# A change to a kernel

A Trainium2 kernel in Tile for eight cores. Each change is traced through the code before it is run; then its result is given, and at the end why.

## The inputs

From the reference program:

~~~python
D_MODEL = 1024
BATCH = 1
SEQ = 256
DEPTH = 1
CHUNK = 64
MIX_W = D_MODEL
POOL_W = MIX_W // 2
CONV_W = MIX_W - POOL_W
POOL_WINDOWS = (2, 4, 8, 16)
N_POOL_GROUPS = len(POOL_WINDOWS)
POOL_GROUP_W = POOL_W // N_POOL_GROUPS
N_CONV_GROUPS = 4
CONV_K = 3
IN_PROJ_W = POOL_W + 3 * CONV_W
MEM_LEN = 256
N_XHEADS = 4
XHEAD_DIM = D_MODEL // N_XHEADS
N_EXPERTS = 32
TOP_K = 4
D_FF = D_MODEL
SWIGLU_LIMIT = 7.0
SWIGLU_ALPHA = 1.702
EXPERT_BLOCK = 256
RMS_EPS = 1e-5
kernel_name = "hybrid_pool_conv_xattn_moe_encoder"
_drawn_inputs = setup_float32
def setup_float32(seed: int = 0) -> dict:
    key = jax.random.key(0)
    ks = jax.random.split(key, 24)
    f32 = jnp.float32
    nrm = lambda k, shape, scale: jax.random.normal(k, shape, f32) * scale
    gain = lambda k, shape: 1.0 + 0.05 * jax.random.normal(k, shape, f32)
    L = DEPTH
    return {
        "x": jax.random.normal(ks[0], (BATCH, SEQ, D_MODEL), f32),
        "mem": jax.random.normal(ks[1], (BATCH, MEM_LEN, D_MODEL), f32),
        "g_mix": gain(ks[2], (L, D_MODEL)),
        "w_in": nrm(ks[3], (L, D_MODEL, IN_PROJ_W), D_MODEL ** -0.5),
        "w_pool": nrm(ks[4], (L, N_POOL_GROUPS, POOL_GROUP_W, POOL_GROUP_W), POOL_GROUP_W ** -0.5),
        "pool_scale": 1.0 + 0.1 * jax.random.normal(ks[5], (L, POOL_W), f32),
        "conv_w": nrm(ks[6], (L, CONV_K, CONV_W), CONV_K ** -0.5),
        "w_out": nrm(ks[7], (L, MIX_W, D_MODEL), MIX_W ** -0.5),
        "g_xattn": gain(ks[8], (L, D_MODEL)),
        "g_mem": gain(ks[9], (L, D_MODEL)),
        "w_q": nrm(ks[10], (L, D_MODEL, D_MODEL), D_MODEL ** -0.5),
        "w_k": nrm(ks[11], (L, D_MODEL, D_MODEL), D_MODEL ** -0.5),
        "w_v": nrm(ks[12], (L, D_MODEL, D_MODEL), D_MODEL ** -0.5),
        "w_o": nrm(ks[13], (L, D_MODEL, D_MODEL), D_MODEL ** -0.5),
        "g_moe": gain(ks[14], (L, D_MODEL)),
        "w_router": nrm(ks[15], (L, D_MODEL, N_EXPERTS), D_MODEL ** -0.5),
        "b_router": nrm(ks[16], (L, N_EXPERTS), 0.01),
        "w_gate_up": nrm(ks[17], (L, N_EXPERTS, D_MODEL, 2 * D_FF), D_MODEL ** -0.5),
        "b_gate_up": nrm(ks[18], (L, N_EXPERTS, 2 * D_FF), 0.01),
        "w_down": nrm(ks[19], (L, N_EXPERTS, D_FF, D_MODEL), D_FF ** -0.5),
        "b_down": nrm(ks[20], (L, N_EXPERTS, D_MODEL), 0.01),
        "g_final": gain(ks[21], (D_MODEL,)),
    }
def setup_float32(seed=0):
    import zlib
    import numpy as np
    out = dict(_drawn_inputs(seed))
    spreads = {}
    factors = {'g_xattn': 3.219,
     'g_mem': 4.112,
     'b_gate_up': 35.745,
     'b_down': 40.721,
     'g_moe': 2.812,
     'b_router': 7.214}
    for name, (base, spread) in spreads.items():
        noise = np.random.default_rng([zlib.crc32(name.encode()), seed]).standard_normal(out[name].shape)
        drawn = base * np.exp(spread * noise) if base else spread * noise
        out[name] = __import__('jax').numpy.asarray(drawn.astype(out[name].dtype))
    for name, factor in factors.items():
        out[name] = (out[name] * factor).astype(out[name].dtype)
    return out
def setup_inputs():
    return {k: jnp.asarray(v).astype(jnp.bfloat16) for k, v in setup_float32(0).items()}
~~~

## The kernel

This version passes the check below. Parts that the changes do not touch are left out, as marked.

~~~python
import concourse.bass as bass
import concourse.tile as tile
from concourse import mybir
BF = mybir.dt.bfloat16
F16 = mybir.dt.float16
F32 = mybir.dt.float32
I32 = mybir.dt.int32
ALU = mybir.AluOpType
ACTF = mybir.ActivationFunctionType
AX = mybir.AxisListType
ET = mybir.EngineType
EPS = 1e-5
CAP = 64
OV = CAP
DEPTH = 4
RING = 28
A8 = ("core_a", "core_b", "hbm")
A4 = ("core_a", "core_b")
def input_shard_spec():
    return {
        "w_pool": (None, A4, "hbm", None),
        "pool_scale": (None, A4),
# ... lines 23 to 31 left out
def kernel(tc, ins, outs):
    nc = tc.nc
    out = outs[0]
    PE, DVE, ACT, POOL, SP = nc.tensor, nc.vector, nc.scalar, nc.gpsimd, nc.sync
    pid_sp = SP.partition_id()
    pid_v = DVE.partition_id()
    groups = [list(range(8))]
    def bc(ap, dim, n):
        a = ap.unsqueeze(dim)
        shape = list(a.shape)
        shape[dim] = n
        return a.broadcast_to(shape)
# ... lines 44 to 49 left out
    ):
        def big(shape=(128, 512), dt=F32, name="big"):
            return ps.tile(list(shape), dt, name=name, tag="big", bufs=2)
        def res(shape=(128, 512), dt=F32, name="res"):
            return ps.tile(list(shape), dt, name=name, tag="res", bufs=2)
        def misc(shape=(128, 512), dt=F32, name="misc"):
            return ps.tile(list(shape), dt, name=name, tag="misc", bufs=2)
        def gu(shape=(128, 512), dt=F32, name="gu"):
            return ps.tile(list(shape), dt, name=name, tag="gu", bufs=2)
        def slot():
            return ring.tile([128, 2048], BF, name="w")
        rowi = kp.tile([128, 256], F32, name="rowi")
        coli = kp.tile([128, 1], F32, name="coli")
        pi = kp.tile([128, 1], I32, name="pi")
        veca = kp.tile([32, 128], BF, name="veca")
        vecb = kp.tile([64, 128], BF, name="vecb")
        wtab = kp.tile([128, 8], F32, name="wtab")
        negh = kp.tile([128, 2], F32, name="negh")
# ... lines 68 to 70 left out
        for tt in range(2):
# ... lines 72 to 87 left out
        wpl = kp.tile([128, 128], BF, name="wpl")
        POOL.dma_start(out=wpl[0:64, :], in_=ins["w_pool"][0, 0])
        POOL.dma_start(out=wpl[64:128, :], in_=ins["w_pool"][0, 0])
        POOL.dma_start(out=vecb[16:24, :], in_=ins["g_mem"][0].rearrange("(r c) -> r c", c=128))
        POOL.dma_start(out=vecb[24:32, :], in_=ins["g_moe"][0].rearrange("(r c) -> r c", c=128))
# ... lines 93 to 96 left out
        mem = slot()[:].rearrange("p (a d) -> p a d", a=2)
        for tt in range(2):
# ... lines 99 to 107 left out
        gxa = kp.tile([128, 1024], BF, name="gxa")
        grow = kp.tile([1, 1024], BF, name="grow")
        SP.dma_start(out=grow[:], in_=ins["g_xattn"][0:1, :])
        wr = kp.tile([128, 8, 32], BF, name="wr")
        POOL.dma_start(out=wr[:], in_=ins["w_router"][0].rearrange("(k p) n -> p k n", p=128))
        brt = kp.tile([32, 32], BF, name="brt")
        POOL.dma_start(out=brt[:], in_=bc(ins["b_router"][0, :], 0, 32))
        bgu = kp.tile([128, 2048], BF, name="bgu")
        res_r = kp.tile([96, 1024], BF, name="res_r")
        res_l = kp.tile([96, 32], BF, name="res_l")
        gfin = kp.tile([32, 1024], BF, name="gfin")
        POOL.dma_start(out=res_r[64:96, :], in_=ins["b_down"][0])
        POOL.dma_start(out=gfin[:], in_=bc(ins["g_final"][:], 0, 32))
        T1 = kp.tile([128, 8, 2, 256], BF, name="T1")
        T2 = kp.tile([128, 8, 2, 256], BF, name="T2")
        pb_ = kp.tile([128, 4096], BF, name="partb")
        rb_ = kp.tile([128, 4096], BF, name="recvb")
        ab_ = kp.tile([128, 2112], BF, name="gathb")
# ... lines 126 to 131 left out
        recv5 = [rb_[:, h * 1024:(h + 1) * 1024].rearrange("p (a d) -> p a d", a=2) for h in range(2)]
        hn3a = ab_[:, 0:2112].rearrange("p (a d) -> p a d", a=2)
        fin = rb_[:, 2048:4096].rearrange("p (a d) -> p a d", a=2)
        recv6 = rb_[:, 0:2048].rearrange("p (a d) -> p a d", a=2)
        fin2 = ab_[:, 0:2048].rearrange("p (a d) -> p a d", a=2)
        hn2r = kp.tile([128, 2048], BF, name="hn2r")
        outs_ = hn2r[0:32, 0:1024]
        hn3s = hn2r[0:32, 0:1056]
        ident = kp.tile([128, 128], BF, name="ident")
        identf = kp.tile([128, 128], F32, name="identf")
        identh = kp.tile([128, 128], F16, name="identh")
        band = kp.tile([128, 2, 256], BF, name="band")
        inv = kp.tile([128, 256], F32, name="inv")
        pidf = kp.tile([128, 1], F32, name="pidf")
        winf = kp.tile([128, 1], F32, name="winf")
        gTa = kp.tile([128, 32], F32, name="gTa")
        gT = kp.tile([128, 64], F32, name="gT")
        sel = kp.tile([128, 2, 128], BF, name="sel")
        selx = kp.tile([128, 2, 128], BF, name="selx")
        sel3 = kp.tile([128, 128], BF, name="sel3")
        tri = kp.tile([128, 128], BF, name="tri")
        ones = kp.tile([128, 128], BF, name="ones")
        onef = kp.tile([128, 128], F32, name="onef")
        esel = kp.tile([128, 4, CAP], BF, name="esel")
        wrf = kp.tile([128, 8, 32], F32, name="wrf")
        brf = kp.tile([32, 32], F32, name="brf")
        zero = kp.tile([128, 32], BF, name="zero")
        DVE.memset(zero[:], 0.0)
        DVE.memset(ones[:], 1.0)
        DVE.memset(negh[:], -0.5)
        DVE.tensor_scalar(ident[:], rowi[:, 0:128], coli[:, 0:1], None, ALU.is_equal)
        DVE.tensor_copy(identf[:], ident[:])
        DVE.tensor_copy(pidf[:], rowi[:, bass.ds(pid_v, 1)])
        DVE.tensor_copy(winf[:], wtab[:, bass.ds(pid_v, 1)])
        cnt = wk.tile([128, 256], F32, name="cnt", tag="kb", bufs=10)
        DVE.tensor_scalar(cnt[:, 0:128], rowi[:, 0:128], 1.0, winf[:, 0:1], ALU.add, ALU.min)
        dd = wk.tile([128, 256], F32, name="dd", tag="kb", bufs=10)
        m2 = wk.tile([128, 256], F32, name="m2", tag="kb", bufs=10)
        DVE.tensor_scalar(dd[:, 0:144], rowi[:, 0:144], coli[:, 0:1], None, ALU.subtract)
        DVE.tensor_scalar(m2[:, 0:144], dd[:, 0:144], 0.0, None, ALU.is_ge)
        DVE.scalar_tensor_tensor(m2[:, 0:144], dd[:, 0:144], winf[:, 0:1], m2[:, 0:144], ALU.is_lt, ALU.mult)
        m1 = wk.tile([128, 128], F32, name="m1", tag="kb", bufs=10)
        DVE.memset(band[:, 0, 144:256], 0.0)
        DVE.tensor_copy(band[:, 0, 128:144], m2[:, 128:144])
        def row_square(src, ss, tt):
            jk = wk.tile([128, 1024], BF, name="jk")
            ACT.activation(jk[:], src[:, tt, :], ACTF.Square, accum_out=ss[:, tt:tt + 1])
        def rows_finish(ss, name):
            ms = wk.tile([128, 2], F32, name=name + "_ms")
            POOL.tensor_scalar(ms[:], ss[:], 1.0 / 1024, EPS, ALU.mult, ALU.add)
            r = wk.tile([128, 2], F32, name=name + "_r")
            POOL.tensor_tensor(r[:], ms[:], negh[:], ALU.pow)
            return r
        def raw_transpose(src):
            pts = [(big, misc)[h % 2]((128, 2, 256), BF, name="pt") for h in range(4)]
            for kt in range(8):
                for tt in range(2):
                    PE.transpose(pts[kt % 4][:, kt // 4, tt * 128:(tt + 1) * 128], src[:, tt, kt * 128:(kt + 1) * 128], ident[:])
            return pts
        def gained(pts, gain, dst, between=None):
            for kt in range(8):
                p = pts[kt % 4][:, kt // 4, :]
                g = gain[:, kt:kt + 1]
                ACT.activation(dst[:, kt, 0, :], p, ACTF.Copy, scale=g)
                DVE.scalar_tensor_tensor(dst[:, kt, 1, :], p, g, dst[:, kt, 0, :], ALU.mult, ALU.subtract)
                if kt == 3 and between is not None:
                    between()
        def warm(n, f=misc, into=None):
            src = T1[:, 7:8, :, :].rearrange("p a h t -> p (a h t)")
            if into is None:
                pw = f(name="pwarm")
                for _ in range(n):
                    PE.matmul(pw[:], ident[:], src, start=True, stop=True)
            else:
                for _ in range(n):
                    PE.matmul(into, zero[:], src, start=False, stop=False, skip_group_check=True)
        DVE.scalar_tensor_tensor(m1[:], dd[:, 0:128], 0.0, cnt[:, 0:128], ALU.is_equal, ALU.mult)
        DVE.tensor_tensor(band[:, 0, 0:128], m2[:, 0:128], m1[:], ALU.subtract)
        pva = gu((128, 32), BF, name="pva")
        PE.transpose(pva[:], veca[:], ident[0:32, 0:32])
        DVE.tensor_copy(gTa[:], pva[:])
        xpt = raw_transpose(x)
        xss = wk.tile([128, 2], F32, name="x_ss")
        row_square(x, xss, 0)
        DVE.scalar_tensor_tensor(band[:, 1, 128:256], dd[:, 0:128], 0.0, winf[:, 0:1].broadcast_to([128, 128]), ALU.is_equal, ALU.mult)
        DVE.tensor_tensor(band[:, 1, 128:256], m2[:, 0:128], band[:, 1, 128:256], ALU.subtract)
        DVE.reciprocal(inv[:, 0:16], cnt[:, 0:16])
        DVE.tensor_scalar(inv[:, 16:256], rowi[:, 16:256], 0.0, inv[:, 15:16], ALU.mult, ALU.add)
        gained(xpt, gTa, T1[:], between=lambda: row_square(x, xss, 1))
        rx = rows_finish(xss, "x")
        pin = [gu((128, 256), name="pin") for _ in range(2)]
        for kt in range(8):
            for hl in range(2):
                for tt in range(2):
                    PE.matmul(pin[tt][:], T1[:, kt, hl, tt * 128:(tt + 1) * 128], wi[:, kt, :],
                              start=kt == 0 and hl == 0, stop=kt == 7 and hl == 1)
        pvb = misc((128, 64), BF, name="pvb")
        PE.transpose(pvb[:], vecb[:], ident[0:64, 0:64])
        DVE.tensor_copy(gT[:], pvb[:])
        DVE.tensor_scalar(gT[:, 24:32], gT[:, 24:32], 32.0, None, ALU.mult)
        POOL.tensor_copy(woc[64:128, :], woc[0:64, :])
        uu = wk.tile([128, 2, 2, 64], BF, name="u")
        zg = wk.tile([128, 2, 128], F32, name="zg", tag="kb", bufs=10)
        gcs = wk.tile([128, 2, 64], F32, name="gcs")
        for tt in range(2):
            r = rx[:, tt:tt + 1]
            ACT.activation(uu[:, tt, 0, :], pin[tt][:, 0:64], ACTF.Copy, scale=r)
            DVE.scalar_tensor_tensor(uu[:, tt, 1, :], pin[tt][:, 0:64], r, uu[:, tt, 0, :], ALU.mult, ALU.subtract)
        for tt in range(2):
            r = rx[:, tt:tt + 1]
            ACT.activation(gcs[:, tt, :], pin[tt][:, 128:192], ACTF.Copy, scale=r)
            ACT.activation(zg[:, tt, 64:128], pin[tt][:, 64:128], ACTF.Copy, scale=r)
            DVE.scalar_tensor_tensor(zg[:, tt, 0:64], pin[tt][:, 192:256], r, gcs[:, tt, :], ALU.mult, ALU.mult)
        warm(8)
        pd = misc((64, 256), name="pd")
        for hl in range(2):
            PE.matmul(pd[:], uu[:, 0, hl, :], band[:, 0, :], start=hl == 0, stop=False)
        for hl in range(2):
            PE.matmul(pd[:, 128:256], uu[:, 1, hl, :], band[:, 1, 128:256], start=False, stop=hl == 1)
        pz = big((128, 256), name="pz")
        for tt in range(2):
            PE.transpose(pz[:, tt * 128:(tt + 1) * 128], zg[:, tt, :], identf[:])
        d2 = wk.tile([128, 256], BF, name="d2")
        ACT.copy(d2[0:64, :], pd[:])
        DVE.tensor_tensor(d2[64:128, :], pd[:], d2[0:64, :], ALU.subtract)
        pp = misc((128, 256), name="pp")
        PE.matmul(pp[:], wpl[:], d2[:], start=True, stop=True)
        warm(4, gu)
        zc = wk.tile([64, 256], F32, name="zc", tag="kb", bufs=10)
        ACT.activation(zc[:], pz[0:64, :], ACTF.Copy, scale=gT[0:64, 35:36])
        gbT = wk.tile([64, 256], F32, name="gbT", tag="kb", bufs=10)
        ACT.copy(gbT[:], pz[64:128, :])
        ypf = wk.tile([128, 256], F32, name="ypf", tag="kb", bufs=10)
        yp = wk.tile([128, 2, 256], BF, name="yp", tag="kb", bufs=10)
        DVE.scalar_tensor_tensor(ypf[:], pp[:], gT[:, 32:33], inv[:], ALU.mult, ALU.mult)
        ACT.copy(yp[:, 0, :], ypf[:])
        DVE.scalar_tensor_tensor(zc[:, 1:256], pz[0:64, 0:255], gT[0:64, 34:35], zc[:, 1:256], ALU.mult, ALU.add)
        DVE.scalar_tensor_tensor(zc[:, 2:256], pz[0:64, 0:254], gT[0:64, 33:34], zc[:, 2:256], ALU.mult, ALU.add)
        DVE.tensor_tensor(yp[:, 1, :], ypf[:], yp[:, 0, :], ALU.subtract)
        DVE.tensor_tensor(zc[:], zc[:], gbT[:], ALU.mult)
        yc = wk.tile([128, 256], BF, name="yc")
# ... lines 273 to 275 left out
        for tt in range(2):
            ts_ = slice(tt * 128, (tt + 1) * 128)
            for h in range(2):
                pb = (big, gu)[tt](name="pb")
                hs = slice(h * 512, (h + 1) * 512)
                PE.matmul(pb[:], yp[:, 0, ts_], wop[:, hs], start=True, stop=False)
                PE.matmul(pb[:], yp[:, 1, ts_], wop[:, hs], start=False, stop=False)
                pbs.append((pb, ts_, hs))
        for pb, ts_, hs in pbs:
            PE.matmul(pb[:], yc[:, ts_], woc[:, hs], start=False, stop=True)
        for i, (pb, ts_, hs) in enumerate(pbs):
            tt, h = i // 2, i % 2
            hi = part1[:, tt, h * 512:(h + 1) * 512]
            lo = part1[:, tt, 1024 + h * 512:1024 + (h + 1) * 512]
            ACT.copy(hi, pb[:])
            DVE.tensor_tensor(lo, pb[:], hi, ALU.subtract)
        p16 = wk.tile([128, 2], I32, name="p16")
        pm16 = wk.tile([128, 2], F32, name="pm16")
        pxo = wk.tile([128, 1], F32, name="pxo")
        DVE.tensor_single_scalar(p16[:, 0:1], pi[:], 15, ALU.bitwise_and)
        DVE.tensor_single_scalar(p16[:, 1:2], pi[:], 31, ALU.bitwise_and)
        DVE.tensor_copy(pm16[:], p16[:])
        DVE.scalar_tensor_tensor(pxo[:], pidf[:], -16.0, coli[:], ALU.mult, ALU.add)
        row16 = rowi[:, 0:16]
        for m in (sel, selx):
            DVE.memset(m[:], 0.0)
        for t in range(2):
            for m, c in ((selx, pxo[:, 0:1]), (sel, pm16[:, 0:1])):
                o = m[:, t, :].rearrange("p (g a t) -> p g a t", a=2, t=16)[:, :, t, :]
                DVE.tensor_scalar(o, bc(row16, 1, 4), c, None, ALU.is_equal)
        DVE.tensor_scalar(sel3[:].rearrange("p (g t) -> p g t", t=32), bc(rowi[:, 0:32], 1, 4), pm16[:, 1:2], None, ALU.is_equal)
        for h in range(2):
            pgx = misc(name="pgx")
            PE.matmul(pgx[:], ones[0:1, :], grow[:, h * 512:(h + 1) * 512], start=True, stop=True)
            DVE.tensor_scalar(gxa[:, h * 512:(h + 1) * 512], pgx[:], 32.0, None, ALU.mult)
        DVE.tensor_copy(identh[:], ident[:])
        hist = []
        def load_chunk(e, i):
            t = slot()
            for a in range(2):
                if i < 8:
                    src = ins["w_gate_up"][0, e, i * 128:(i + 1) * 128, a * 1024:(a + 1) * 1024]
                elif e < 3:
                    src = ins["w_down"][0, e, (i - 8) * 256 + a * 128:(i - 8) * 256 + (a + 1) * 128, :]
                else:
                    dh, r = (i - 8) // 2, ((i - 8) % 2) * 512 + a * 256
                    src = ins["w_down"][0, e, r:r + 256, dh * 512:(dh + 1) * 512].rearrange("(k p) d -> p k d", p=128)
                o = t[:, a * 1024:(a + 1) * 1024]
                if e == 3 and i >= 8:
                    o = o.rearrange("p (k d) -> p k d", k=2)
                d = SP.dma_start(out=o, in_=src)
                if len(hist) >= DEPTH:
                    tc.add_manual_dep(d.ins, hist[-DEPTH].ins.name,
                                      mybir.DependencyInfo(mybir.DependencyClass.Sync, mybir.DependencyReason.DATA),
                                      reason="load depth")
                hist.append(d)
            return t
        A2A = "R (S t) a d -> S (R t) a d"
        AG = "R (a t) d -> S (R t) a d"
        with tc.collective(replica_groups=groups, sems=9, shared_outs=[rb_[:], ab_[:]]) as cc:
            s1, s2, s3, s4, s5, s6, s7, s8, s9 = cc.sems
            def a2a(dst, src, sem, pat=A2A, buf=None):
                n = cc.remote_dma_broadcast_einops(dst, src, remote_sem=sem, rearrange=pat, sizes={"t": 16})
                cc.wait_inc(sem, n, acquire=[(rb_ if buf is None else buf)[:]])
            def ag(dst, src, sem):
                n = cc.remote_dma_broadcast_einops(dst, src, remote_sem=sem, repeat=AG, sizes={"t": 16})
                cc.wait_inc(sem, n, acquire=[dst])
            a2a(recv1, part1, s1)
            POOL.memset(onef[:], 1.0)
            mpt = raw_transpose(mem)
            mss = wk.tile([128, 2], F32, name="m_ss")
            pr = [res(name="pr") for _ in range(2)]
            for h in range(2):
                for tt in range(2):
                    PE.matmul(pr[h][:], selx[:, tt, :], x[:, tt, h * 512:(h + 1) * 512], start=tt == 0, stop=False,
                              skip_group_check=True)
            gained(mpt, gT[:, 16:24], T2[:])
            kT = kp.tile([128, 2, 2, 256], BF, name="kT")
            vv = kp.tile([128, 2, 256], F16, name="vv")
            pks = [gu((128, 256), name="pk") for _ in range(2)]
            pvs = [big((128, 256), name="pvv") for _ in range(2)]
            for i in range(4):
                kt, hl = i // 2, i % 2
                for dt_ in range(2):
                    PE.matmul(pks[dt_][:], wkk[:, kt, dt_ * 128:(dt_ + 1) * 128], T2[:, kt, hl, :], start=i == 0, stop=False)
            row_square(mem, mss, 0)
            row_square(mem, mss, 1)
            rm = rows_finish(mss, "m")
            def rows_square(pr, n, name):
                ss = [wk.tile([128, 1], F32, name=name + "_ss%d" % h) for h in range(2)]
                for h in range(2):
                    jk = wk.tile([128, 512], BF, name="jkq", tag="kb", bufs=10)
                    ACT.activation(jk[0:n, :], pr[h][0:n, :], ACTF.Square, accum_out=ss[h][0:n, :])
                ms = wk.tile([128, 1], F32, name=name + "_ms")
                DVE.tensor_scalar(ms[0:n, :], ss[0][0:n, :], ss[1][0:n, 0:1], 1024 * EPS, ALU.add, ALU.add)
                r = wk.tile([128, 1], F32, name=name + "_r")
                POOL.tensor_tensor(r[0:n, :], ms[0:n, :], negh[0:n, 0:1], ALU.pow)
                return r
            for h in range(2):
                for i in range(4):
                    tt, hl = i // 2, i % 2
                    c = hl * 1024 + h * 512
                    PE.matmul(pr[h][:], sel[:, tt, :], recv1[:, tt, c:c + 512], start=False, stop=i == 3,
                              skip_group_check=True)
            dgs = []
            for tt in range(2):
                dg = wk.tile([128, 128], F32, name="dg", bufs=2)
                DVE.tensor_scalar(dg[:], identf[:], rm[:, tt:tt + 1], None, ALU.mult)
                dgs.append(dg)
            for i in range(4, 16):
                kt, hl = i // 2, i % 2
                for dt_ in range(2):
                    PE.matmul(pks[dt_][:], wkk[:, kt, dt_ * 128:(dt_ + 1) * 128], T2[:, kt, hl, :], start=False, stop=i == 15)
            prb = misc((128, 256), name="prb")
            for tt in range(2):
                PE.matmul(prb[:, tt * 128:(tt + 1) * 128], onef[:], dgs[tt][:], start=True, stop=True)
# ... lines 392 to 396 left out
            hgt = wk.tile([128, 2, 512], F32, name="hg")
# ... lines 398 to 406 left out
            rmb = wk.tile([128, 256], F32, name="rmb", tag="kb", bufs=10)
            DVE.tensor_copy(rmb[:], prb[:])
            kfs = []
            for dt_ in range(2):
                kf = wk.tile([128, 256], F32, name="kf", tag="kb", bufs=10)
# ... lines 412 to 419 left out
            qT = kp.tile([128, 2, 2, 128], BF, name="qT")
# ... lines 421 to 443 left out
            nm = wk.tile([128, 1], F32, name="nm")
            sm = wk.tile([128, 1], F32, name="sm")
            rs = wk.tile([128, 1], F32, name="rs")
            DVE.tensor_reduce(nm[:], psc[:], AX.X, ALU.max, negate=True)
            pe_ = wk.tile([128, 256], F16, name="pe")
# ... lines 449 to 452 left out
            pT = kp.tile([128, 2, 128], F16, name="pT")
# ... lines 454 to 459 left out
            oT = wk.tile([128, 2, 128], F16, name="oT")
# ... lines 461 to 480 left out
            DVE.tensor_scalar(gfin[:], gfin[:], 32.0, None, ALU.mult)
            def bias_gate_up(e, pgu):
                for o, dst in zip((0, 1024), pgu):
                    for ft in range(8):
                        PE.matmul(dst[:, ft * CAP:(ft + 1) * CAP], bgu[:, o + ft * 128:o + (ft + 1) * 128], esel[:, e, :],
                                  start=ft == 0, stop=False, skip_group_check=True)
            for h in range(2):
                PE.matmul(pr[h][:], sel3[:], recv3[:, h * 512:(h + 1) * 512], start=False, stop=True, skip_group_check=True)
            h2 = wk.tile([32, 1024], F32, name="h2")
# ... lines 490 to 502 left out
            bias_gate_up(0, pgu0)
            warm(13, big)
            lg = wk.tile([32, 32], F32, name="lg")
            DVE.scalar_tensor_tensor(lg[:], pl[:], r2[:, 0:1], brf[:], ALU.mult, ALU.add)
            m8 = wk.tile([32, 8], F32, name="m8")
            DVE.max(m8[:], lg[:])
            nm0 = wk.tile([32, 1], F32, name="nm0")
            DVE.tensor_scalar(nm0[:], m8[:, 0:1], -1.0, None, ALU.mult)
            ex = wk.tile([32, 32], F32, name="ex")
            ACT.activation(ex[:], lg[:], ACTF.Exp, bias=nm0[:, 0:1])
            em = wk.tile([32, 32], F32, name="em")
            es = wk.tile([32, 1], F32, name="es")
            DVE.scalar_tensor_tensor(em[:], lg[:], m8[:, 3:4], ex[:], ALU.is_ge, ALU.mult, accum_out=es[:])
            er = wk.tile([32, 1], F32, name="er")
            DVE.reciprocal(er[:], es[:])
            DVE.tensor_scalar(hn3s[:, 1024:1056], em[:], er[:, 0:1], None, ALU.mult)
            ag(hn3a, hn3s, s4)
            pgt = misc((32, 32), BF, name="pgt")
            PE.transpose(pgt[:], hn3s[:, 1024:1056], ident[0:32, 0:32])
            DVE.tensor_copy(res_l[64:96, :], pgt[:])
            POOL.tensor_copy(res_l[0:64, :], sel3[0:64, 0:32])
            ACT.copy(res_r[0:32, :], h2[:])
            POOL.tensor_tensor(res_r[32:64, :], h2[:], res_r[0:32, :], ALU.subtract)
            extra = T2[:].rearrange("p k h t -> p (k h t)")[:, 2048:4096].rearrange("p (a d) -> p a d", a=2)
            myg = wk.tile([128, 2, 4], F32, name="myg")
            DVE.tensor_copy(myg[:], hn3a[:, :, bass.ds(pid_v * 4 + 1024, 4)])
            msk = wk.tile([128, 2, 4], BF, name="msk")
            DVE.tensor_scalar(msk[:], myg[:], 0.0, None, ALU.is_gt)
            ppos = misc((128, 2, 4), name="ppos")
            PE.matmul(ppos[:, 0, :], tri[:], msk[:, 0, :], start=True, stop=True)
            PE.matmul(ppos[:, 1, :], ones[:], msk[:, 0, :], start=True, stop=False)
            PE.matmul(ppos[:, 1, :], tri[:], msk[:, 1, :], start=False, stop=True)
            pos = wk.tile([128, 2, 4], F32, name="pos")
            DVE.tensor_scalar(pos[:], msk[:], -1024.0, 1024.0, ALU.mult, ALU.add)
            DVE.tensor_tensor(pos[:], pos[:], ppos[:], ALU.add)
            mska = wk.tile([128, 2, 32], BF, name="mska")
            pct = big((128, 32), name="pct")
            mxf = wk.tile([128, 1], F32, name="mxf")
            mxi = wk.tile([128, 1], I32, name="mxi")
            P = wk.tile([128, 2, 4, CAP], BF, name="P", tag="kb", bufs=10)
            for tt in range(2):
                DVE.tensor_tensor(P[:, tt, :, :], bc(rowi[:, 0:CAP], 1, 4),
                                  bc(pos[:, tt, :], 2, CAP), ALU.is_equal)
            xg = T2[:].rearrange("p k h t -> p (k h t)")[:, 0:2048].rearrange("p (k e c) -> p k e c", k=8, e=4)
            for k2 in range(4):
                px = (big, misc)[k2 % 2]((128, 2, 4 * CAP), name="px")
                for kk in range(2):
                    kt = k2 * 2 + kk
                    for tt in range(2):
                        PE.matmul(px[:, kk, :], hn3a[:, tt, kt * 128:(kt + 1) * 128],
                                  P[:, tt, :, :].rearrange("p e c -> p (e c)"),
                                  start=tt == 0, stop=tt == 1)
                for kk in range(2):
# ... lines 556 to 558 left out
                    if kk == 0:
                        DVE.tensor_scalar(o, px[:, kk, :], g, None, ALU.mult)
                    else:
                        ACT.activation(o, px[:, kk, :], ACTF.Copy, scale=g)
            GT = kp.tile([128, 4, 2, 128], BF, name="GT")[:]
            pG = misc((128, 4, 2, 128), BF, name="pG")
            Pgs = []
            for tt in range(2):
                Pg = wk.tile([128, 4, 2, CAP], BF, name="Pg", tag="kb", bufs=10)
                for dup in range(2):
                    DVE.tensor_tensor(Pg[:, :, dup, :], P[:, tt, :, :], bc(myg[:, tt, :], 2, CAP), ALU.mult)
                Pgs.append(Pg)
            def gate_transposes():
                for tt in range(2):
                    for e in range(4):
                        PE.transpose(pG[:, e, tt, :], Pgs[tt][:, e, :, :].rearrange("p a c -> p (a c)"), ident[:])
                DVE.tensor_copy(GT, pG[:])
            gus = T1[:].rearrange("p k h t -> p (k h t)").bitcast(F32)
# ... lines 577 to 580 left out
            def overflow(e):
# ... lines 582 to 588 left out
                G2 = wk.tile([hn, 2, 2, 128], BF, name="G2", tag="kb", bufs=10)
# ... lines 590 to 602 left out
                for ft in range(8):
# ... lines 604 to 609 left out
                    for s_ in range(2):
# ... lines 611 to 613 left out
                        for kt in range(8):
                            PE.matmul(p[:], blk[:, s_, kt, :], xg2[:, kt, :], start=False, stop=kt == 7)
                        ps2.append(p)
                    DVE.tensor_scalar(gl[:, 0:n], ps2[0][:], 7.0, None, ALU.min)
                    ACT.activation(sg[:, 0:n], gl[:, 0:n], ACTF.Silu, scale=1.702)
                    DVE.tensor_scalar(ul[:, 0:n], ps2[1][:], 7.0, -7.0, ALU.min, ALU.max)
                    DVE.scalar_tensor_tensor(av2[:, ft, :], ul[:, 0:n], 1.0, sg[:, 0:n], ALU.add, ALU.mult)
                for dh in range(2):
                    ds_ = slice(dh * 512, (dh + 1) * 512)
                    py2 = [misc(name="py2") for _ in range(2)]
                    for r in range(2):
                        wd = wsc.rearrange("p (k d) -> p k d", k=4)
                        POOL.dma_start(out=wd, in_=ins["w_down"][0, e, r * 512:(r + 1) * 512, ds_].rearrange("(k p) d -> p k d", p=128))
                        for k4 in range(4):
                            ft = r * 4 + k4
# ... lines 629 to 631 left out
                    for b in range(2):
                        y = wk.tile([hn, 512], BF, name="ys2", tag="kb", bufs=10)
                        ACT.activation(y[:], py2[b][0:hn, :], ACTF.Copy, scale=1 / 1.702)
                        ys2.append(y)
                    for tt in range(2):
                        p = big(name="pe2")
                        for b in range(2):
                            PE.matmul(p[:], G2[:, b, tt, :], ys2[b][:], start=b == 0, stop=b == 1)
                        DVE.tensor_tensor(extra[:, tt, ds_], extra[:, tt, ds_], p[:], ALU.add)
            def gate_up(e):
                w = wts[e]
                if e == 0:
                    pg, pu = pgu0
                else:
                    pg, pu = gu(name="pg"), gu(name="pu")
                    bias_gate_up(e, (pg, pu))
                for kt in range(8):
                    for o, dst in ((0, pg), (1024, pu)):
                        for ft in range(8):
                            PE.matmul(dst[:, ft * CAP:(ft + 1) * CAP], w[kt][:, o + ft * 128:o + (ft + 1) * 128],
                                      xg[:, kt, e, :], start=False, stop=kt == 7, skip_group_check=True)
                    if e == 3 and kt > 4:
                        warm(2)
                av = act[e] = wk.tile([128, 8, CAP], BF, name="av", tag="kb", bufs=10)
                av_ = av[:].rearrange("p f c -> p (f c)")
                for hf in range(2):
                    c = slice(hf * 256, (hf + 1) * 256)
                    DVE.tensor_scalar(gl[:, c], pg[:, c], 7.0, None, ALU.min)
                    ACT.activation(sg[:, c], gl[:, c], ACTF.Silu, scale=1.702)
                    DVE.tensor_scalar(ul[:, c], pu[:, c], 7.0, -7.0, ALU.min, ALU.max)
                    DVE.scalar_tensor_tensor(av_[:, c], ul[:, c], 1.0, sg[:, c], ALU.add, ALU.mult)
            def down(e):
                w, av = wts[e], act[e]
                py = misc((128, 512), name="py")
                for ft in range(8):
                    for dh in range(2):
                        PE.matmul(py[dh * 64:(dh + 1) * 64, :], av[:, ft, :],
                                  w[8 + ft // 2][:, (ft % 2) * 1024 + dh * 512:(ft % 2) * 1024 + (dh + 1) * 512],
                                  start=ft == 0, stop=ft == 7, tile_position=(0, dh * 64))
                ysb = wk.tile([128, 512], BF, name="ysb", tag="kb", bufs=10)
                DVE.tensor_scalar(ysb[:, 0:256], py[:, 0:256], 1 / 1.702, None, ALU.mult)
                ACT.activation(ysb[:, 256:512], py[:, 256:512], ACTF.Copy, scale=1 / 1.702)
                def combine():
                    if not acc:
                        acc.extend([f(name="acc") for _ in range(2)] for f in (res, big))
                    for tt in range(2):
                        for dh in range(2):
                            PE.matmul(acc[tt][dh][:], GT[dh * 64:(dh + 1) * 64, e, tt, :], ysb[dh * 64:(dh + 1) * 64, :],
                                      start=e == 0, stop=False, tile_position=(dh * 64, 0), skip_group_check=True)
                return combine
            ys3 = [wk.tile([128, 512], BF, name="ysb", tag="kb", bufs=10) for _ in range(2)]
            py3 = []
            def last_down_half(dh):
                w, av = wts[3], act[3]
                ds_ = slice(dh * 64, (dh + 1) * 64)
                py = misc((128, 512), name="py")
                py3.append(py)
                for ft in range(8):
                    PE.matmul(py[ds_, :], av[:, ft, :], w[8 + 2 * dh + ft // 4][:, (ft % 4) * 512:(ft % 4 + 1) * 512],
                              start=ft == 0, stop=ft == 7, tile_position=(0, dh * 64))
                DVE.tensor_scalar(ys3[dh][ds_, 0:256], py[ds_, 0:256], 1 / 1.702, None, ALU.mult)
                ACT.activation(ys3[dh][ds_, 256:512], py[ds_, 256:512], ACTF.Copy, scale=1 / 1.702)
            def last_combine(dh):
                ds_ = slice(dh * 64, (dh + 1) * 64)
                for tt in range(2):
                    PE.matmul(acc[tt][dh][:], GT[ds_, 3, tt, :], ys3[dh][ds_, :], start=False, stop=True,
                              tile_position=(dh * 64, 0), skip_group_check=True)
                DVE.tensor_copy(part5[dh][:, 0, :], acc[0][dh][:])
                ACT.copy(part5[dh][:, 1, :], acc[1][dh][:])
                return cc.remote_dma_broadcast_einops(recv5[dh], part5[dh], remote_sem=(s5, s7)[dh], rearrange=A2A,
                                                      sizes={"t": 16})
            gate_up(0)
            gate_transposes()
            gate_up(1)
            DVE.tensor_scalar(mska[:], hn3a[:, :, 1024:1056], 0.0, None, ALU.is_gt)
            for tt in range(2):
                PE.matmul(pct[:], ones[:], mska[:, tt, :], start=tt == 0, stop=tt == 1)
            DVE.tensor_reduce(mxf[:], pct[:], AX.X, ALU.max)
            DVE.tensor_copy(mxi[:], mxf[:])
            c0 = down(0)
            gate_up(2)
            c0()
            c1 = down(1)
            c2 = down(2)
            c1()
            c2()
            gate_up(3)
            prf = [gu(name="prf") for _ in range(2)]
            last_down_half(0)
            last_down_half(1)
            n5 = [last_combine(0), last_combine(1)]
            for dh in range(2):
                hs = slice(dh * 512, (dh + 1) * 512)
                PE.matmul(prf[dh][0:32, :], res_l[:], res_r[:, hs], start=True, stop=False, skip_group_check=True)
            warm(4, into=prf[1][0:32, :])
            def final_norm(recv, waits, dst, sem):
                for dh in range(2):
                    if waits is not None:
                        cc.wait_inc((s5, s7)[dh], waits[dh], acquire=[recv5[dh]])
                    for tt in range(2):
                        PE.matmul(prf[dh][0:32, :], sel[:, tt, 0:32], recv(dh, tt), start=False,
                                  stop=tt == 1, skip_group_check=True)
                r3 = rows_square(prf, 32, "h3")
                hg3 = [hgt[0:32, h, :] for h in range(2)]
                for h in range(2):
                    hs = slice(h * 512, (h + 1) * 512)
                    DVE.tensor_tensor(hg3[h], prf[h][0:32, :], gfin[:, hs], ALU.mult)
                DVE.tensor_scalar(outs_[:, 0:512], hg3[0], r3[0:32, 0:1], None, ALU.mult)
                ACT.activation(outs_[:, 512:1024], hg3[1], ACTF.Copy, scale=r3[0:32, 0:1])
                ag(dst, outs_, sem)
            out_v = out[0].rearrange("(a p) d -> p a d", p=128)
            final_norm(lambda dh, tt: recv5[dh][:, tt, :], n5, fin, s6)
            SP.dma_start(out=out_v, in_=fin)
            most = nc.values_load(mxi[0:1, 0:1], engines=(ET.PE, ET.DVE, ET.Activation, ET.Pool), min_val=0, max_val=256)
            with tc.If(most > OV, preferred_fallthrough_block=False):
                DVE.tensor_scalar(extra, fin, 0.0, 0.0, ALU.is_lt, ALU.mult)
                for e in range(4):
                    overflow(e)
                a2a(recv6, extra, s8)
                final_norm(lambda dh, tt: recv6[:, tt, dh * 512:(dh + 1) * 512], None, fin2, s9)
                POOL.dma_start(out=out_v, in_=fin2)
~~~

## The check

Each version is built for the chip and then run in the instruction-level simulator with its race detector on. The run must end, and the outputs must be finite and agree with the reference within bounds. A version can fail by a data race, a semaphore race, a deadlock, NaN or inf, wrong values, a read of memory that it has not written, or a refusal by the build. The simulator fills memory that was never written with NaN and refuses most reads of bytes that still belong to an earlier tile. Tile gives a tile its slot at its first write; tiles of one tag take their slots in the order in which the code first writes them, while other ready work may be reordered; a deadlock over slots is found when the kernel is built.

## Change 1, to the kernel above

~~~diff
--- before.py
+++ after.py
@@ -161,6 +161,20 @@
         DVE.memset(negh[:], -0.5)
         DVE.tensor_scalar(ident[:], rowi[:, 0:128], coli[:, 0:1], None, ALU.is_equal)
         DVE.tensor_copy(identf[:], ident[:])
+        p16 = wk.tile([128, 2], I32, name="p16")
+        pm16 = wk.tile([128, 2], F32, name="pm16")
+        pxo = wk.tile([128, 1], F32, name="pxo")
+        def sel_columns(m, c):
+            for t in range(2):
+                o = m[:, t, :].rearrange("p (g a t) -> p g a t", a=2, t=16)[:, :, t, :]
+                DVE.tensor_scalar(o, bc(rowi[:, 0:16], 1, 4), c, None, ALU.is_equal)
+        DVE.tensor_single_scalar(p16[:, 0:1], pi[:], 15, ALU.bitwise_and)
+        DVE.tensor_single_scalar(p16[:, 1:2], pi[:], 31, ALU.bitwise_and)
+        DVE.tensor_copy(pm16[:], p16[:])
+        POOL.memset(sel[:], 0.0)
+        POOL.memset(selx[:], 0.0)
+        DVE.tensor_scalar(sel3[:].rearrange("p (g t) -> p g t", t=32), bc(rowi[:, 0:32], 1, 4), pm16[:, 1:2], None, ALU.is_equal)
+        DVE.tensor_copy(identh[:], ident[:])
         DVE.tensor_copy(pidf[:], rowi[:, bass.ds(pid_v, 1)])
         DVE.tensor_copy(winf[:], wtab[:, bass.ds(pid_v, 1)])
         cnt = wk.tile([128, 256], F32, name="cnt", tag="kb", bufs=10)
@@ -230,6 +244,9 @@
         DVE.tensor_copy(gT[:], pvb[:])
         DVE.tensor_scalar(gT[:, 24:32], gT[:, 24:32], 32.0, None, ALU.mult)
         POOL.tensor_copy(woc[64:128, :], woc[0:64, :])
+        DVE.scalar_tensor_tensor(pxo[:], pidf[:], -16.0, coli[:], ALU.mult, ALU.add)
+        sel_columns(selx, pxo[:, 0:1])
+        sel_columns(sel, pm16[:, 0:1])
         uu = wk.tile([128, 2, 2, 64], BF, name="u")
         zg = wk.tile([128, 2, 128], F32, name="zg", tag="kb", bufs=10)
         gcs = wk.tile([128, 2, 64], F32, name="gcs")
@@ -289,26 +306,10 @@
             lo = part1[:, tt, 1024 + h * 512:1024 + (h + 1) * 512]
             ACT.copy(hi, pb[:])
             DVE.tensor_tensor(lo, pb[:], hi, ALU.subtract)
-        p16 = wk.tile([128, 2], I32, name="p16")
-        pm16 = wk.tile([128, 2], F32, name="pm16")
-        pxo = wk.tile([128, 1], F32, name="pxo")
-        DVE.tensor_single_scalar(p16[:, 0:1], pi[:], 15, ALU.bitwise_and)
-        DVE.tensor_single_scalar(p16[:, 1:2], pi[:], 31, ALU.bitwise_and)
-        DVE.tensor_copy(pm16[:], p16[:])
-        DVE.scalar_tensor_tensor(pxo[:], pidf[:], -16.0, coli[:], ALU.mult, ALU.add)
-        row16 = rowi[:, 0:16]
-        for m in (sel, selx):
-            DVE.memset(m[:], 0.0)
-        for t in range(2):
-            for m, c in ((selx, pxo[:, 0:1]), (sel, pm16[:, 0:1])):
-                o = m[:, t, :].rearrange("p (g a t) -> p g a t", a=2, t=16)[:, :, t, :]
-                DVE.tensor_scalar(o, bc(row16, 1, 4), c, None, ALU.is_equal)
-        DVE.tensor_scalar(sel3[:].rearrange("p (g t) -> p g t", t=32), bc(rowi[:, 0:32], 1, 4), pm16[:, 1:2], None, ALU.is_equal)
         for h in range(2):
             pgx = misc(name="pgx")
             PE.matmul(pgx[:], ones[0:1, :], grow[:, h * 512:(h + 1) * 512], start=True, stop=True)
-            DVE.tensor_scalar(gxa[:, h * 512:(h + 1) * 512], pgx[:], 32.0, None, ALU.mult)
-        DVE.tensor_copy(identh[:], ident[:])
+            ACT.activation(gxa[:, h * 512:(h + 1) * 512], pgx[:], ACTF.Copy, scale=32.0)
         hist = []
         def load_chunk(e, i):
             t = slot()
@@ -342,13 +343,13 @@
                 cc.wait_inc(sem, n, acquire=[dst])
             a2a(recv1, part1, s1)
             POOL.memset(onef[:], 1.0)
-            mpt = raw_transpose(mem)
-            mss = wk.tile([128, 2], F32, name="m_ss")
             pr = [res(name="pr") for _ in range(2)]
             for h in range(2):
                 for tt in range(2):
                     PE.matmul(pr[h][:], selx[:, tt, :], x[:, tt, h * 512:(h + 1) * 512], start=tt == 0, stop=False,
                               skip_group_check=True)
+            mpt = raw_transpose(mem)
+            mss = wk.tile([128, 2], F32, name="m_ss")
             gained(mpt, gT[:, 16:24], T2[:])
             kT = kp.tile([128, 2, 2, 256], BF, name="kT")
             vv = kp.tile([128, 2, 256], F16, name="vv")
@@ -650,12 +651,11 @@
                         for ft in range(8):
                             PE.matmul(dst[:, ft * CAP:(ft + 1) * CAP], w[kt][:, o + ft * 128:o + (ft + 1) * 128],
                                       xg[:, kt, e, :], start=False, stop=kt == 7, skip_group_check=True)
-                    if e == 3 and kt > 4:
-                        warm(2)
                 av = act[e] = wk.tile([128, 8, CAP], BF, name="av", tag="kb", bufs=10)
                 av_ = av[:].rearrange("p f c -> p (f c)")
-                for hf in range(2):
-                    c = slice(hf * 256, (hf + 1) * 256)
+                nh = 2 if e == 3 else 1
+                for hf in range(nh):
+                    c = slice(hf * 512 // nh, (hf + 1) * 512 // nh)
                     DVE.tensor_scalar(gl[:, c], pg[:, c], 7.0, None, ALU.min)
                     ACT.activation(sg[:, c], gl[:, c], ACTF.Silu, scale=1.702)
                     DVE.tensor_scalar(ul[:, c], pu[:, c], 7.0, -7.0, ALU.min, ALU.max)
@@ -703,11 +703,6 @@
             gate_up(0)
             gate_transposes()
             gate_up(1)
-            DVE.tensor_scalar(mska[:], hn3a[:, :, 1024:1056], 0.0, None, ALU.is_gt)
-            for tt in range(2):
-                PE.matmul(pct[:], ones[:], mska[:, tt, :], start=tt == 0, stop=tt == 1)
-            DVE.tensor_reduce(mxf[:], pct[:], AX.X, ALU.max)
-            DVE.tensor_copy(mxi[:], mxf[:])
             c0 = down(0)
             gate_up(2)
             c0()
@@ -715,15 +710,22 @@
             c2 = down(2)
             c1()
             c2()
+            DVE.tensor_scalar(mska[:], hn3a[:, :, 1024:1056], 0.0, None, ALU.is_gt)
+            for tt in range(2):
+                PE.matmul(pct[:], ones[:], mska[:, tt, :], start=tt == 0, stop=tt == 1)
+            DVE.tensor_reduce(mxf[:], pct[:], AX.X, ALU.max)
+            DVE.tensor_copy(mxi[:], mxf[:])
             gate_up(3)
             prf = [gu(name="prf") for _ in range(2)]
             last_down_half(0)
             last_down_half(1)
-            n5 = [last_combine(0), last_combine(1)]
             for dh in range(2):
                 hs = slice(dh * 512, (dh + 1) * 512)
                 PE.matmul(prf[dh][0:32, :], res_l[:], res_r[:, hs], start=True, stop=False, skip_group_check=True)
-            warm(4, into=prf[1][0:32, :])
+            n5 = [last_combine(0)]
+            warm(2, into=prf[1][0:32, :])
+            n5.append(last_combine(1))
+            warm(3, into=prf[1][0:32, :])
             def final_norm(recv, waits, dst, sem):
                 for dh in range(2):
                     if waits is not None:
@@ -731,11 +733,11 @@
                     for tt in range(2):
                         PE.matmul(prf[dh][0:32, :], sel[:, tt, 0:32], recv(dh, tt), start=False,
                                   stop=tt == 1, skip_group_check=True)
-                r3 = rows_square(prf, 32, "h3")
                 hg3 = [hgt[0:32, h, :] for h in range(2)]
                 for h in range(2):
                     hs = slice(h * 512, (h + 1) * 512)
                     DVE.tensor_tensor(hg3[h], prf[h][0:32, :], gfin[:, hs], ALU.mult)
+                r3 = rows_square(prf, 32, "h3")
                 DVE.tensor_scalar(outs_[:, 0:512], hg3[0], r3[0:32, 0:1], None, ALU.mult)
                 ACT.activation(outs_[:, 512:1024], hg3[1], ACTF.Copy, scale=r3[0:32, 0:1])
                 ag(dst, outs_, sem)
~~~

### Trace

**Step 1. Hunks, in order.**
- Hunk 1: `p16`, `pm16`, `sel3` and `identh` are built at the top. `sel` and `selx` are zeroed by POOL instead of DVE, and a helper `sel_columns` is defined.
- Hunk 2: `pxo` and the columns of `selx` and `sel` are written after the `woc` copy.
- Hunk 3: the old block goes, with the name `row16`. `gxa` is evacuated by ACT.
- Hunk 4: the four `pr` matmuls (tag `res`) go before `raw_transpose(mem)` (tags `big`, `misc`).
- Hunk 5: `warm(2)` leaves `gate_up(3)` (tag `misc`). The activation runs in one 512-column pass for e = 0..2.
- Hunks 6 and 7: the `mska`/`pct`/`mxf`/`mxi` block moves from after `gate_up(1)` to after `c2()` (`pct` has tag `big`).
- Hunk 7 also puts the opening `prf` matmuls before `last_combine(0)` and splits the warms 2 + 3.
- Hunk 8: in `final_norm`, `hg3` comes before `rows_square`.

**Step 2. Moved names.** `sel_columns` reads `rowi`, `p16` reads `pi`, and `pxo` reads `pidf` and `coli`. `rowi` and `coli` are already read by the unchanged `ident` line just above. `pidf` is written in the top block, before `pxo`. The writer of `pi` is in left-out lines (68 to 87 include set-up code), so it cannot be quoted. The old read of `pi` came later, and nothing printed between the two places writes it. `pm16` columns 0 and 1 both come from `p16`, which the two bitwise ops fill before the copy. `row16` has no printed use outside the removed block.

**Step 3. Are the selectors the same values?** For t = 0, the view `(g a t)` with a=2, t=16 indexes a=0: columns 0..15, 32..47, 64..79, 96..111. For t = 1 it indexes a=1: 16..31 and so on. The input `bc(rowi[:, 0:16], 1, 4)` is [128, 4, 16], matching. The rest must be zero, and `POOL.memset(sel[:], 0.0)` and its `selx` twin precede the column writes in program order. This is a write after write between POOL and DVE on one tile, which Tile tracks and orders with a semaphore. POOL writes SBUF only here, which is legal. `sel3` covers 4 × 32 = 128 columns, so it needs no memset.

**Step 4. `gxa` on ACT.** The operation is Copy with scale 32.0 from PSUM to bf16 SBUF, on [128, 512]. Reading PSUM is allowed to ScalarE, the output is in SBUF, and the product is computed in fp32 as before. The two `pgx` tiles take `misc` slots and are released by these ACT reads instead of DVE reads. No accuracy question remains.

**Step 5. `pr` before the mem transposes.** The matmuls for h = 0, 1 use tt = 0 with `start=True`, then tt = 1. `pr` has tag `res` with two slots, and the next `res` tiles are `acc`, much later. `raw_transpose` touches only `big` and `misc`, so no slot order inside one tag changes. Operands: `selx` was finished in hunk 2, and `x` was transposed earlier. The later `sel` matmuls with `start=False` still follow in the same banks, and the mem transposes, which clear their own banks' bits, sit in other banks because two live tiles never share a bank.

**Step 6. `gate_up` slices.** For e = 0, nh = 1: `c` = 0:512. For e = 3, nh = 2: hf = 0 gives 0:256 and hf = 1 gives 256:512. `gl`, `sg` and `ul` were already addressed up to column 512. `pg` and `pu` are 512 fp32, exactly one bank. Every column of `av` is written. The removed warms wrote scratch that nothing reads.

**Step 7. The moved `pct`: can it find a slot?** `big` has `bufs=2`. At the first `combine`, c0, `acc.extend([f(name="acc") for _ in range(2)] for f in (res, big))` makes acc[0] two `res` tiles and acc[1] two `big` tiles. Both `big` slots are then held until `ACT.copy(part5[dh][:, 1, :], acc[1][dh][:])` in `last_combine`. The `pct` matmul now follows c2() in the code, so at that place both slots are taken, where formerly `pct` was written and reduced before c0 opened `acc`.

Is that a cycle? First-write order for the tag is px(k2=0), px(k2=2), acc[1][0], acc[1][1], pct. `pct` needs acc[1][0] released. That needs `last_combine(0)`: `GT`, `ys3[0]`, acc[0][0] and acc[1][0]. `ys3[0]` needs `last_down_half(0)`, whose `py` is `misc`, after `gate_up(3)`, whose `pg` and `pu` are `gu`. None reads `pct`, `mxf` or `mxi`, and none takes a new `big` tile.

So the dependency graph has no loop. A deadlock would need the PE order to be the text order. A slot goes to a tile at its first write, and other ready work may pass a matmul waiting for a slot, so `gate_up(3)`, the last downs and `last_combine(0)` can be scheduled ahead. `pct` then runs after the `ACT.copy` of acc[1][0]. This is the tightest place in the change.

**Step 8. After the delayed `pct`.** Its tt = 0 matmul has `start=True` in the released bank, and the tt = 1 matmul adds. The DVE reduce and copy give `mxi`, read by `values_load` after the `SP.dma_start` of the output in text order, which is a tracked dependency. The next printed `big` tile is `pe2` inside the `If`, whose condition depends on `mxi`, so `pct` is already reduced by then. `hn3a` is in `ab_`. Before the `If`, the remaining printed broadcasts target `rb_` (`recv5`, `fin`), so the gathered gates are intact. Only `fin2`, inside the `If`, reuses `ab_`.

**Step 9. `prf` earlier.** `prf` takes `gu` slots after `pg` and `pu` of e = 3 are read. For dh = 0 and 1, `res_l` and `res_r` with K = 96 open the group in partitions 0..31 with `start=True`. `res_l` and `res_r` are fully written before `hn3a` is read (rows 64:96 of `res_r` by DMA). Next come 2 warms and then 3 into `prf[1]`, with a zero stationary operand and no start. They add 0 unless `T1[:, 7]` holds NaN or inf. That slice is 512 bf16, the last 256 fp32 words of `gus`. Where `gl`, `sg` and `ul` lie is left out, but three 512-word buffers leave those words free if packed from zero, and the former `warm(4, into=...)` read the same slice after the same writes. `acc` and `prf` are separate banks, so neither group's start clears the other.

**Step 10. Sends.** `last_combine(0)` still sends on s5 and `last_combine(1)` on s7. `n5` holds two counts in that order, and `waits[dh]` indexes them alike. No increment or wait is added or lost.

**Step 11. `final_norm`.** `hg3` reads `prf` on DVE and the squares read it on ACT. Both only read PSUM, and Tile serialises two engines on one bank. `r3` is still computed before the two scale lines. The `kb` allocation sequence is unchanged, since `hgt` is not in that tag.

**Step 12. Weighing.** No changed value, missing writer or lost wait was found. The riskiest access is the `pct` matmul behind two live `acc` tiles. It is closed by `ACT.copy(part5[dh][:, 1, :], acc[1][dh][:])`, which frees a slot without needing `pct`. The residual risk is a build-time slot deadlock, if the scheduler could not pass the waiting matmul. The forecast is a pass.

Verdict before the run: it passes the check (chance of passing: 74 in 100).

### Result

The version deadlocked.

~~~text
concourse.bass_interp.DeadlockException: Deadlock detected!
Tile pct_801 (needed by I-1510, InstMatmult from kernel.py::715) is waiting for a slot of tag 'big' of pool 'ps' (bufs=2); all of that tag's slots are held by acc_1455, acc_1456.
If the tiles on a line above must be live at the same time, raise bufs= for their tag or give some of them another tag.
Core 0, ins I-1511, InstMatmult from kernel.py::715 deadlocked waiting for instruction I-1510, InstMatmult from kernel.py::715 to start in instruction I-1511
Core 0, ins I-1512, InstTensorReduce from kernel.py::716 deadlocked waiting for instruction I-1511, InstMatmult from kernel.py::715 to complete in instruction I-1512
Core 0, ins I-1513, InstTensorCopy from kernel.py::717 deadlocked waiting for instruction I-1512, InstTensorReduce from kernel.py::716 to complete in instruction I-1513
Core 0, ins I-1516, InstMatmult from kernel.py::486 deadlocked waiting for instruction I-1511, InstMatmult from kernel.py::715 to start in instruction I-1516
Core 0, ins I-1517, InstMatmult from kernel.py::486 deadlocked waiting for instruction I-1516, InstMatmult from kernel.py::486 to start in instruction I-1517
Core 0, ins I-1518, InstMatmult from kernel.py::486 deadlocked waiting for instruction I-1517, InstMatmult from kernel.py::486 to start in instruction I-1518
Core 0, ins I-1519, InstMatmult from kernel.py::486 deadlocked waiting for instruction I-1517, InstMatmult fr
~~~

## Trying a fix

The message says that `pct_801` waits for a slot of tag `big` (bufs=2), both held by `acc_1455` and `acc_1456`. The first combine, `c0()`, fills `acc[1]` with two `big` tiles. They are freed only by the copies in `last_combine`, which need `gate_up(3)` and the last downs. The diff's move of the `pct` matmuls below `c2()` puts them on PE ahead of that work. I-1516, the bias matmul at line 486, waits for I-1511 to start, and I-1511 waits for I-1510, so the holders are never released. The message is cut at I-1519. The repair must supply a slot that frees without later PE work. Tag `misc` does: `py` of `down(1)` and `down(2)` needs only its `ysb` reads. Moving the block above `c0()` would undo the reordering.

~~~diff
--- before.py
+++ after.py
@@ -538,5 +538,5 @@
             DVE.tensor_tensor(pos[:], pos[:], ppos[:], ALU.add)
             mska = wk.tile([128, 2, 32], BF, name="mska")
-            pct = big((128, 32), name="pct")
+            pct = misc((128, 32), name="pct")
             mxf = wk.tile([128, 1], F32, name="mxf")
             mxi = wk.tile([128, 1], I32, name="mxi")
~~~

With tag `misc`, `pct` takes the slot of `py` from `down(1)` once its two readers finish, and the DVE reduce frees it before the second `py` of `last_down_half` needs it. No bank is added, as `misc` keeps bufs=2. The `acc` tiles keep both `big` slots undisturbed. What remains is a second fault hidden by the deadlock, such as in the reordered `prf` group or `final_norm`; neither shows one in printed lines, so a pass is likely. Chance of passing: 88 in 100.

The patched version passed the check.

The pass confirms that tag `misc` frees `pct` from the slots of `acc`; the patched version was not run on a chip. The patch cures the fault for the check and keeps the late block. Its price is that the second `py` of `last_down_half` needs the slot of `pct`, so it waits for the reduce. "Moving the block above `c0()` would undo the reordering" is too strong: between `gate_up(2)` and `c0()` part of the move would remain.

## Why change 1 failed

The deciding rule, borne out by the code and the message, is that, where the build keeps an engine's instructions in their written order (here I-1516 waits for I-1511 to start), a matmul must not wait for a slot whose release needs matmuls placed behind it on the same queue. In the kernel before the change, `pct` was written and reduced before `c0()` opened `acc`, so both `big` slots could pass to `acc[1]` afterwards.

On a chip. The build stops while the instructions are being ordered, so no program exists and nothing reaches a chip.

The trace in hindsight. Step 7 went wrong. It found the two live `acc` tiles and the order px, px, acc, acc, pct, then closed with "So the dependency graph has no loop" and the claim that `gate_up(3)` and the downs "can be scheduled ahead". It counted data and slot dependencies only and turned "may be reordered" into a guarantee that TensorE work would pass the blocked matmul.

The printed order shows the danger before any run: `c2()`, the `pct` matmuls, `gate_up(3)`, `last_down_half`, `last_combine`, whose matmuls all issue on PE, with the copies that release `acc[1]` last. The Trainium skill's TensorE page says that matmuls start and complete in program order, so only the ordering done in the build could have put later matmuls ahead, and that needed proof. Step 12 repeated the error by calling the `ACT.copy` the closing line, although the matmuls feeding that copy are on the blocked queue. Step 8 rests on step 7: the "released bank" in which it starts `pct` is never released in the failing version. The patched version keeps the late block with `pct` in another tag and passes, which leaves the slot wait as the fault to find.

To carry over. When a change moves a tile's first write past those of other tiles of its tag, list which tiles hold the tag's `bufs` slots at each first write in the new order. If their release needs instructions written after the waiting one on the same engine, and the build keeps that engine's instructions in their written order, count that as a cycle and do not rely on reordering.
